# A change to a kernel

A Trainium2 kernel in Tile. Each change is traced through the code before it is run; then its result is given, and at the end why.

## The inputs

From the reference program:

~~~python
D_MODEL = 1024
BATCH = 1
SEQ = 2048
DEPTH = 1
D_MIX = D_MODEL
ATT_HEADS = 4
ATT_QK_DIM = 64
ATT_V_DIM = 128
ATT_WIDTH = ATT_HEADS * ATT_V_DIM
ATT_QK_COLS = ATT_HEADS * 2 * ATT_QK_DIM
CONV_WIDTH = D_MIX // 4
CONV_K = 3
RWKV_HEAD = 64
RWKV_WIDTH = D_MIX // 4
RWKV_HEADS = RWKV_WIDTH // RWKV_HEAD
DECAY_LORA = 64
ICLR_LORA = 64
RWKV_SHIFT_COLS = 3 * RWKV_WIDTH + DECAY_LORA + ICLR_LORA
IN_COLS = 2 * ATT_QK_COLS + 2 * ATT_WIDTH + 4 * CONV_WIDTH + RWKV_SHIFT_COLS + RWKV_WIDTH
N_BUCKETS = 32
MAX_DISTANCE = 128
Q_BLOCK = 128
NEG_INF = -1e30
NORM_EPS = 1e-6
SUBLN_EPS = 1e-5
GN_EPS = 64e-5
kernel_name = 'hybrid_diffattn_shortconv_rwkv7'
_first_inputs = setup_inputs
_narrow_inputs = setup_inputs
~~~

The reference program's inputs, by name, type and shape:

~~~text
x: float32 [1, 2048, 1024]
norm_g: float32 [1, 1024]
w_in: float32 [1, 1024, 4224]
w_out: float32 [1, 1024, 1024]
final_norm_g: float32 [1024]
rel_bias: float32 [32, 4]
lam_qk: float32 [1, 4, 64]
subln_g: float32 [1, 128]
conv_w: float32 [1, 3, 256]
rwkv_mu: float32 [1, 896]
w0: float32 [1, 256]
w_up: float32 [1, 64, 256]
a0: float32 [1, 256]
a_up: float32 [1, 64, 256]
k_k: float32 [1, 256]
k_a: float32 [1, 256]
r_k: float32 [1, 4, 64]
lnx_g: float32 [1, 256]
lnx_b: float32 [1, 256]
~~~

## The kernel

This version passes the check below. Parts that the changes do not touch are left out, as marked.

~~~python
import math
from contextlib import ExitStack
import numpy as np
import concourse.bass as bass
import concourse.bacc as _bacc
import concourse.tile as tile
from concourse import bass_utils, mybir
from concourse._compat import with_exitstack
F32 = mybir.dt.float32
F32R = mybir.dt.float32r
AF = mybir.ActivationFunctionType
ALU = mybir.AluOpType
AX = mybir.AxisListType
PSUM = bass.MemoryType.PSUM
DRAM = bass.MemoryType.DRAM
S = 2048
D = 1024
# ... lines 18 to 24 stand in the diff
BL = 16
NB = 128 // BL * NQ
NG = 128 // NB
GW = BL // NG
P = 128
NORM_EPS = 1e-6
SUBLN_EPS = 1e-5
GN_EPS = 64e-5
NEG = -1e30
PB = (16, 16)
KB_ = (4, 5)
VB_ = (4, 5)
START = (26.477, 25.0)
UNIT = (1.0, 0.894)
DELAY = (15.0, 30.0)
CDELAY = (1, 1)
VDELAY = (1, 1)
VPACE = (1.01, 1.01)
VRUSH = 1.5
OPREP = 172
SM = 16
E2 = 6
T512 = 0.216
MANUAL = True
VERBOSE = False
WRB = 1
N0 = 44
N1 = 30
N2 = 150
HL = (11.457, 4.0)
HS = 4.0
HB = 4.102
ON_ACT = (0, 0, 0, 0)
# ... lines 58 to 65 stand in the diff
LQ = (0.9, 0.5, 0.385, 3.0, 2.0)
FL = (3, 4)
# ... lines 68 to 74 stand in the diff
_o = 0
for _n, _w in (("norm_g", 8), ("conv_w", 6), ("mu", 7), ("w0", 2), ("a0", 2), ("k_k", 2), ("k_a", 2),
               ("r_k", 2), ("lnx_g", 2), ("lnx_b", 2), ("subln", 1)):
    VEC[_n] = _o
    _o += _w
NVEC = _o
def _table(cols):
    t, o = {}, 0
    for n, w in cols:
        t[n] = (o, w)
        o += w
    return t, o
CON, NCON = _table((("ident", 128), ("vmean", 1), ("ones", 1)))
CONR, NCONR = _table((("le", 64), ("lt", 64), ("scan", WR), ("hones", 2), ("bones", 128), ("cmat", 128),
                      ("eye", BL * GW), ("hmean", 2), ("id64", 64), ("hi16", 1), ("id16", 16), ("id16b", 16)))
T_Q, T_K, T_V, T_ZA, T_CB, T_CC, T_CH, T_ZC, T_RW, T_ZR = 0, 4, 8, 12, 16, 18, 20, 22, 24, 31
def host_consts():
    c, cr = np.zeros((P, NCON), np.float32), np.zeros((P, NCONR), np.float32)
# ... lines 93 to 97 left out
    put("ident", np.eye(P))
    put("le", (p[:, None] % 64) <= t[None])
    put("lt", (p[:, None] % 64) < t[None])
    put("scan", np.broadcast_to((np.arange(WR) % 64) != 0, (P, WR)))
# ... lines 102 to 105 left out
    eye = np.eye(BL).reshape(BL, NG, GW).transpose(1, 0, 2).reshape(NG, BL * GW)
# ... lines 107 to 112 left out
    put("id64", (p[:, None] % 64) == t[None])
# ... lines 114 to 128 left out
def trunk(ctx, tc, a, o, phases="RTO"):
    nc = tc.nc
    mm = nc.tensor.matmul
    dma = nc.sync.dma_start
    tt, stt, ts = nc.vector.tensor_tensor, nc.vector.scalar_tensor_tensor, nc.vector.tensor_scalar
    act, cpy = nc.scalar.activation, nc.scalar.copy
    def pool(stack, name, bufs=1, side=None, space=None):
        kw = {} if space is None else dict(space=space)
        return stack.enter_context(tc.tile_pool(name=name, bufs=bufs, side=side, reuse_waits="tile", **kw))
    cp = pool(ctx, "cp", side="left")
# ... lines 139 to 141 left out
    ps_w = pool(ctx, "ps_w", bufs=2, space=PSUM)
# ... lines 143 to 145 left out
    def pw(name):
        return ps_w.tile([P, 512], F32, name=name, tag="w")
    def pS(name):
        return ps_s.tile([P, 512], F32, name=name, tag="s")
    def pA(name):
        return ps_a.tile([P, 512], F32, name=name, tag="a")
    con = cp.tile([P, NCON], F32, name="con")
    dma(con, a["con"])
    vec = cp.tile([P, NVEC], F32, name="vec")
    dma(vec, a["vec"])
    def C(n):
        off, w = CON[n]
        return con[:, off:off + w]
    def V(n, i=0):
        return vec[:, VEC[n] + i:VEC[n] + i + 1]
    ident = C("ident")
    der = cp.tile([P, 24], F32, name="der")
    def DV(i, n=1):
        return der[:, i:i + n]
    ts(DV(0, 7), vec[:, VEC["mu"]:VEC["mu"] + 7], -1.0, 1.0, ALU.mult, ALU.add)
    ts(DV(7, 4), vec[:, VEC["w0"]:VEC["w0"] + 4], 0.5, None, ALU.mult)
    ts(DV(11, 2), vec[:, VEC["k_a"]:VEC["k_a"] + 2], 0.5, None, ALU.mult)
    ts(DV(13, 2), vec[:, VEC["k_a"]:VEC["k_a"] + 2], -0.5, 1.0, ALU.mult, ALU.add)
    ts(DV(15, 1), vec[:, VEC["subln"]:VEC["subln"] + 1], 0.5 * (1.0 - LAM_INIT), None, ALU.mult)
    mexp = cp.tile([P, 16], F32, name="mexp")
    nc.gpsimd.memset(mexp, -0.5)
    carry = cp.tile([P, 7], F32, name="carry")
# ... lines 173 to 181 stand in the diff
    pT = {}
    A = ctx.enter_context(ExitStack())
    ap = pool(A, "ap", side="left")
    def e2(n, w=CK):
        return ap.tile([P, w], F32, name=n, tag="e2", bufs=E2)
    hh = [[None] * NK, [None] * NK]
    hl = [[None] * NK, [None] * NK]
    def stats(c):
        t0 = HT + c * CK
        ss = cp.tile([P, 2, 4], F32, name=f"ss1{c}")
        for j in range(4):
            for i in range(2):
                xt = e2("xt")
                dma(xt, a["x"][t0 + j * P:t0 + (j + 1) * P, i * CK:(i + 1) * CK])
                act(xt, xt, AF.Square, accum_out=ss[:, i, j:j + 1])
        tt(ss[:, 0], ss[:, 0], ss[:, 1], ALU.add)
        ts(ss[:, 0], ss[:, 0], 1.0 / D, NORM_EPS, ALU.mult, ALU.add)
        rs = cp.tile([P, 4], F32, name=f"rs1{c}")
        nc.gpsimd.tensor_tensor(rs, ss[:, 0], mexp[:, :4], ALU.pow)
        return rs
    def scale_x(k, xk, bc, g=None):
        stt(xk, xk, V("norm_g", k) if g is None else g[:, k:k + 1], bc, ALU.mult, ALU.mult)
    def gains(pool):
        ps = pw("gn")
        mm(ps[:, 0:NK], ident, vec[:, VEC["norm_g"]:VEC["norm_g"] + NK], start=True, stop=True)
        g = pool.tile([P, NK], F32, name="gn", bufs=4)
        cpy(g, ps[:, 0:NK])
        return g
    def split_h(c, k, xk, lo):
        hh[c][k] = ap.tile([P, CK], F32R, name=f"hh{c}_{k}")
        hl[c][k] = ap.tile([P, CK], F32R, name=f"hl{c}_{k}")
        cpy(hh[c][k], xk)
        lo(hl[c][k], xk, hh[c][k].bitcast(F32), ALU.subtract)
    def spread(rs, ps=None):
        ps = pj("hbc") if ps is None else ps
        for j in range(4):
            nc.tensor.transpose(ps[:, j * P:(j + 1) * P], rs[:, j:j + 1].broadcast_to([P, P]), ident)
        bc = ap.tile([P, CK], F32, name="ccs", bufs=2)
        cpy(bc, ps)
        return bc
    def load_h0(c, pool):
        xs = []
        for k in range(NK):
            xk = pool.tile([P, CK], F32, name="x0", bufs=2 * NK)
            dma(xk, a["xT"][k * P:(k + 1) * P, c * CK:(c + 1) * CK])
            xs.append(xk)
# ... lines 228 to 230 left out
    def split0(c, xs, pool):
        for k in range(NK):
            home = ap if c else pool
            hh[c][k] = home.tile([P, CK], F32R, name=f"hh{c}_{k}" if c else f"xh{k}")
            hl[c][k] = home.tile([P, CK], F32R, name=f"hl{c}_{k}" if c else f"xl{k}")
            act(hh[c][k], xs[k], AF.Copy, scale=V("norm_g", k))
            stt(hl[c][k], xs[k], V("norm_g", k), hh[c][k].bitcast(F32), ALU.mult, ALU.subtract)
    def squares(xs, pool, add):
        acc = pool.tile([P, CK], F32, name="acc0", bufs=2)
        act(acc, xs[0], AF.Square)
        for k in range(1, NK):
            sq = pool.tile([P, CK], F32, name="sq0", bufs=3)
            act(sq, xs[k], AF.Square)
            add(acc, acc, sq, ALU.add)
        return acc
    def sums(sp, sq):
        for j in range(4):
            mm(sp[:, j:j + 1], sq[:, j * P:(j + 1) * P], C("ones"), start=True, stop=True)
    def root(c, sp):
        ss = cp.tile([P, 4], F32, name=f"ss0{c}")
        ts(ss, sp[:, 0:4], 1.0 / D, NORM_EPS, ALU.mult, ALU.add)
        rs = cp.tile([P, 4], F32, name=f"rs0{c}")
        nc.gpsimd.tensor_tensor(rs, ss, mexp[:, :4], ALU.pow)
        return rs
    def make_h1(c, rs):
        t0 = HT + c * CK
        bc = spread(rs)
        for k in range(NK):
            xk = e2("xk")
            dma(xk, a["xT"][k * P:(k + 1) * P, t0:t0 + CK])
            scale_x(k, xk, bc)
            split_h(c, k, xk, nc.gpsimd.tensor_tensor if k % 2 else tt)
    wpool = [None]
    early_w, early_r = {}, {}
    def fetch_w(ti):
        if wpool[0] is not None:
            wr = wpool[0].tile([P, NK, P], F32, name="wr0", bufs=3)
        else:
            wr = ap.tile([P, NK, P], F32, name="wr", bufs=WRB)
        dma(wr, a["wt"][ti])
        return wr
    def parts(n):
        return [slice(i * NK // n, (i + 1) * NK // n) for i in range(n)]
    def load_w(ti):
        if ti in early_w:
            return early_w.pop(ti)
        wr = early_r.pop(ti) if ti in early_r else fetch_w(ti)
        wh = ap.tile([P, NK, P], F32R, name="wh", bufs=2)
        wl = ap.tile([P, NK, P], F32R, name="wl", bufs=2)
        if wpool[0] is not None or ON_ACT[0]:
            cpy(wh, wr)
# ... lines 282 to 288 left out
    def inproj(ti, evac, chunks):
        wh, wl = load_w(ti)
        for c in chunks:
            ps = pj(f"pj{ti}_{c}")
# ... lines 293 to 295 left out
            for k in range(NK):
                for lhs, rhs in ((wh, hh), (wh, hl), (wl, hh)):
                    mm(ps, lhs[:, k], rhs[c][k], start=(n == 0), stop=(n == 3 * NK - 1))
# ... lines 299 to 305 left out
    def put(key, t):
        d = dtile("p" + "_".join(str(x) for x in key), (P, CK))
        dma(d, t)
        pT[key] = d
    def in_silu(half, ti, key, chunks):
        def ev(c, ps):
            th = e2("th")
            act(th, ps, AF.Tanh, scale=0.5)
            stt(th, th, 1.0, ps, ALU.add, ALU.mult)
            put((key, half * 2 + c), th)
        yield from inproj(ti, ev, chunks)
    def put2(key, hi, lo):
        ds = []
        for n, t in (("h", hi), ("l", lo)):
            d = dtile("p" + "_".join(str(x) for x in key) + n, (P, CK))
            dma(d, t.bitcast(F32))
            ds.append(d)
        pT[key] = ds
    def er(n):
        return ap.tile([P, CK], F32R, name=n, tag="e2", bufs=E2)
    def in_split(half, ti, key, scale, chunks):
        def ev(c, ps):
            hi, lo = er("thi"), er("tlo")
            act(hi, ps, AF.Copy, scale=scale)
            stt(lo, ps, scale, hi.bitcast(F32), ALU.mult, ALU.subtract)
            put2((key, half * 2 + c), hi, lo)
        yield from inproj(ti, ev, chunks)
    def in_v(half, h, chunks):
        def ev(c, ps):
            t = e2("t")
            cpy(t, ps)
            def turn():
                vp = pj("vp")
                for j in range(4):
                    nc.tensor.transpose(vp[:, j * P:(j + 1) * P], t[:, j * P:(j + 1) * P], ident)
                t2 = e2("t2")
                cpy(t2, vp)
                put((f"v{h}", half * 2 + c), t2)
            later.append(turn)
        yield from inproj(T_V + h, ev, chunks)
    def in_shift(half, i, chunks):
        def ev(c, ps):
            if put_off[0] is not None:
                put_off[0].append(lambda: ev2(c, ps))
            else:
                ev2(c, ps)
        def ev2(c, ps):
            raw = e2("raw", CK + 1)
            cpy(raw[:, 0:1], carry[:, i:i + 1])
            s = e2("s")
            if rscale[c] is not None:
                tt(raw[:, 1:], ps, rscale[c], ALU.mult)
                act(s, raw[:, 1:], AF.Copy, scale=DV(i))
            else:
                cpy(raw[:, 1:], ps)
                act(s, ps, AF.Copy, scale=DV(i))
            stt(s, raw[:, 0:CK], V("mu", i), s, ALU.mult, ALU.add)
            cpy(carry[:, i:i + 1], raw[:, CK:CK + 1])
            if i == 6:
                act(s[0:64], s[0:64], AF.Tanh)
            put((f"rw{i}", half * 2 + c), s)
        yield from inproj(T_RW + i, ev, chunks)
    def both(*steps):
        for c in range(2):
            for f, args in steps:
                yield from f(*args, (c,))
            yield ("chunk", c)
    def each(*steps):
        for f, args in steps:
            yield from f(*args, (0, 1))
    def rwkv_steps(half):
        return [(in_shift, (half, i)) for i in (6, 2, 0, 4, 3, 1, 5)] + \
            [(in_silu, (half, T_ZR + ct, f"zr{ct}")) for ct in range(2)]
    def att_steps(half, h):
        return [(in_split, (half, T_K + h, f"k{h}", 1.0)), (in_v, (half, h)),
                (in_split, (half, T_Q + h, f"q{h}", 0.125)), (in_silu, (half, T_ZA + h, f"za{h}"))]
    def conv_steps(half, ct):
        u, y = {}, {}
        def ev_cc(c, ps):
            y[c] = ap.tile([P, CK], F32, name="ccs", bufs=2)
            cpy(y[c], ps)
        def ev_ch(c, ps):
            u = e2("cu", CK + 2)
            cpy(u[:, 0:2], ccarry[:, ct])
            tt(u[:, 2:], y[c], ps, ALU.mult)
            cpy(ccarry[:, ct], u[:, CK:CK + 2])
            ts(y[c], u[:, 0:CK], V("conv_w", ct), None, ALU.mult)
            stt(y[c], u[:, 1:CK + 1], V("conv_w", 2 + ct), y[c], ALU.mult, ALU.add)
            stt(y[c], u[:, 2:CK + 2], V("conv_w", 4 + ct), y[c], ALU.mult, ALU.add)
        def ev_cb(c, ps):
            stt(y[c], y[c], 0.5, ps, ALU.mult, ALU.mult)
        def ev_zc(c, ps):
            th = e2("th")
            act(th, ps, AF.Tanh, scale=0.5)
            stt(th, th, 1.0, ps, ALU.add, ALU.mult)
            nc.gpsimd.tensor_tensor(th, th, y[c], ALU.mult)
            dma(mixd[4 + ct][half * 2 + c], th)
        return [(inproj, (T_CC + ct, ev_cc)), (inproj, (T_CH + ct, ev_ch)), (inproj, (T_CB + ct, ev_cb)),
                (inproj, (T_ZC + ct, ev_zc))]
    def rwkv(half, pool):
        conr = pool.tile([P, NCONR], F32, name="conr")
        dma(conr, a["conr"])
        def C(n):
            if n in CON:
                return con[:, CON[n][0]:CON[n][0] + CON[n][1]]
            off, w = CONR[n]
            return conr[:, off:off + w]
        wup = pool.tile([P, 256], F32, name="wup")
        dma(wup, a["wup"])
# ... lines 415 to 452 stand in the diff
            IPL = T("IPL")
# ... lines 454 to 498 stand in the diff
            r4 = r.rearrange("p (j e t) -> p j e t", j=NJ, e=2)
            for e in range(2):
                tt(RA[:, 1, :, 1 - e], k4[:, :, e], PL5[:, :, e, 0:64], ALU.mult)
                tt(RA[:, 0, :, 1 - e], r4[:, :, e], PL5[:, :, e, 1:65], ALU.mult)
            stt(tha, tha, 1.0, kk, ALU.add, ALU.mult)
            stt(KB[:, :, 1:3].rearrange("p j e t -> p j (e t)"), tha.rearrange("p (j n) -> p j n", j=NJ), -0.5,
# ... lines 505 to 511 stand in the diff
                Gs = [pS("G") for _ in range(2)]
                for q in range(4):
                    j, e = jj * 2 + q // 2, q % 2
                    for h in range(2):
                        mm(Gs[h][:, q * P:(q + 1) * P], KB[h * 64:h * 64 + 64, j, 2 * e:2 * e + 2],
                           RA[h * 64:h * 64 + 64, :, j, 1 - e], start=True, stop=True)
                for h in range(2):
                    G = Gs[h]
                    Gv = G.rearrange("p (j e m t) -> p j e m t", j=2, e=2, m=2)
                    q0 = h * NJ + jj * 2
                    for e in range(2):
                        nr = slice(64 * e, 64 * e + 64)
                        sr = slice(64 - 64 * e, 128 - 64 * e)
# ... lines 525 to 549 stand in the diff
            for j in range(NJ):
                nc.tensor.transpose(ap_[:, j * P:(j + 1) * P], RA[:, 1, j].rearrange("p e t -> p (e t)"), ident)
# ... lines 552 to 561 stand in the diff
                        mm(bvp[64 - 64 * e:128 - 64 * e, (j * 2 + h) * 64:(j * 2 + h + 1) * 64],
                           BB[64 * e:64 * e + 64, h * NJ + j], VU[64 * e:64 * e + 64, j * 2 + e, h * 64:h * 64 + 64],
# ... lines 564 to 579 stand in the diff
            tt(pr, U[:, :, 0:BL:2], Uf[:, 1:BL * BL:2 * BL + 2].unsqueeze(1).broadcast_to([P, BL, h2]), ALU.mult)
            tt(U[:, :, 1:BL:2], U[:, :, 1:BL:2], pr, ALU.add)
            nc.gpsimd.memset(Uf[:, 0:BL * BL:BL + 1], 1.0)
# ... lines 583 to 589 stand in the diff
                   ALU.mult)
                nc.vector.tensor_reduce(Xs[:, i:i + 2], tmp[:, :, :, 0:m], AX.X, ALU.add)
            Zs = T("Zs", (P, GW, BL))
            cpy(Zs, Xs.rearrange("p a b -> p b a"))
            zd = dr.tile([NB, BL, BL], F32, name="zd", bufs=2)
            dma(zd.rearrange("b (g c) i -> (b g) c i", c=GW), Zs)
            for r0 in range(0, P, BL):
# ... lines 597 to 609 stand in the diff
            p4, p5 = p45[:, 0:NQ * 16], p45[:, NQ * 16:NQ * 48]
            blocks = [slice(r0, r0 + 32) for r0 in range(0, P, 32)]
            yield LQ[0]
            for q in range(NQ):
                for rs in blocks:
                    c0 = rs.start % 64
                    mm(p4[rs, q * 16:(q + 1) * 16], N[rs, q, c0:c0 + 32], X[rs, q, 0:16], start=True, stop=True)
            yield LQ[0]
            stt(P0[:, :, 0:16], p4.rearrange("p (q n) -> p q n", n=16), C("hi16"),
                C("id16").unsqueeze(1).broadcast_to([P, NQ, 16]), ALU.mult, ALU.add)
            yield LQ[0]
            for q in range(NQ):
                for rs in blocks:
                    mm(p5[rs, q * 32:(q + 1) * 32], P0[rs, q], Z0[rs, q], start=True, stop=True)
            yield LQ[0]
            for i, rs in enumerate(blocks):
                c0 = rs.start % 64
                (nc.vector.tensor_copy if i % 2 == 0 else cpy)(Z[rs, :, c0:c0 + 32],
                                                               p5[rs].rearrange("p (q n) -> p q n", n=32))
            X = T("X", (P, NQ, 32), bufs=2)
            for rs in blocks[0::2]:
                nc.vector.transpose(X[rs], Z[rs, :, 0:32])
            P1 = T("P1", (P, NQ, 32))
            p45 = pw("p45")
            p4, p5 = p45[:, 0:NQ * 32], p45[:, NQ * 32:2 * NQ * 32]
            yield LQ[0]
            for q in range(NQ):
                for r0 in (0, 64):
                    up, lo = slice(r0, r0 + 32), slice(r0 + 32, r0 + 64)
                    mm(p4[lo, q * 32:(q + 1) * 32], N[up, q, 32:64], X[up, q], start=True, stop=True)
            yield LQ[0]
            cpy(P1[32:64], p4[32:64].rearrange("p (q n) -> p q n", n=32))
            nc.vector.tensor_copy(P1[96:128], p4[96:128].rearrange("p (q n) -> p q n", n=32))
            yield LQ[0]
            for q in range(NQ):
                for r0 in (0, 64):
                    up, lo = slice(r0, r0 + 32), slice(r0 + 32, r0 + 64)
                    mm(p5[up, q * 32:(q + 1) * 32], P1[lo, q], Z[lo, q, 32:64], start=True, stop=True)
            yield LQ[0]
            cpy(Z[0:32, :, 32:64], p5[0:32].rearrange("p (q n) -> p q n", n=32))
# ... lines 650 to 672 stand in the diff
                        hs, q = slice(h * 64, h * 64 + 64), h * NJ + j
                        for e in range(2):
# ... lines 675 to 687 stand in the diff
                    mm(chp[hs, c * 64:(c + 1) * 64], KBm[:, c, hs], VU[:, c, hs], start=(c == 0), stop=True,
# ... lines 689 to 712 stand in the diff
                mm(vpp[:, 2 * j:2 * j + 2], sq[:, j * P:(j + 1) * P], C("hmean"), start=True, stop=True)
            yield LQ[3]
            vsb = tiny("vsb")
# ... lines 716 to 763 stand in the diff
                    more = False
                elif x != "free":
                    yield x
            yield WAIT[1]
    def att_setup(pool):
        rel = pool.tile([32, 4], F32, name="rel")
        dma(rel, a["rel"])
        oh = pool.tile([32, 256], F32, name="oh")
        dma(oh, a["oh"])
        lt = pool.tile([P, CK], F32, name="lt", tag="sq0", bufs=3)[:, 0:256]
        dma(lt, a["lam"].broadcast_to([P, 256]))
        lt = lt.rearrange("p (a b) -> p a b", a=4)
        lq = pool.tile([P, 2, 64], F32, name="lq")
        tt(lq, lt[:, 0:4:2], lt[:, 1:4:2], ALU.mult)
        ls = pool.tile([P, 2], F32, name="ls")
        nc.vector.tensor_reduce(ls, lq, AX.X, ALU.add)
        act(ls, ls, AF.Exp)
        nlam = cp.tile([P, 1], F32, name="nlam")
        tt(nlam, ls[:, 1:2], ls[:, 0:1], ALU.subtract)
        ts(nlam, nlam, -LAM_INIT, None, ALU.add)
        bt = []
        for h in range(4):
            bp = pw("bp")
            mm(bp[:, 0:256], rel[:, h:h + 1].broadcast_to([32, P]), oh, start=True, stop=True)
            bz = pool.tile([P, 512], F32, name="bz", bufs=2)
            nc.gpsimd.memset(bz[:, 256:], NEG)
            cpy(bz[:, 0:256], bp[:, 0:256])
            bd = dtile(f"bd{h}", (P * 512,))
            dma(bd.rearrange("(p w) -> p w", p=P), bz)
            b = cp.tile([P, 256], F32, name=f"bt{h}")
            dma(b, bd[127:127 + 128 * 511].rearrange("(p w) -> p w", p=P)[:, 0:256])
            bt.append(b)
        return nlam, bt
    def attention(half, nlam, bt, pool, after=None):
        pb, kb_, vb_ = PB[half], KB_[half], VB_[half]
        nch = 2 * half + 2
        small = dict(tag="sm", bufs=SM)
        lows = [pool.tile([P, 2, 256], F32R, name=f"QL{i}") for i in range(2)]
        for x in lows:
            for m in range(2):
                os = slice(64 - m * 64, 128 - m * 64)
                nc.gpsimd.memset(x[os, m].bitcast(F32), 0.0)
        def load_k(h, kc):
            kh, kl = need(f"k{h}", kc)
            K = pool.tile([P, 2, CK], F32R, name="K", bufs=kb_)
            for m in range(2):
                ms, os = slice(m * 64, m * 64 + 64), slice(64 - m * 64, 128 - m * 64)
                dma(K[ms, m].bitcast(F32), kh[ms])
                dma(K[os, m].bitcast(F32), kl[ms])
            return K
        def load_v(h, kc):
            Vt = pool.tile([P, CK], F32, name="V", bufs=vb_)
            dma(Vt, need(f"v{h}", kc))
            return Vt
        def load_q(h, pr):
            qc, qo = half * 2 + pr // 2, (pr % 2) * 256
            qh, ql = need(f"q{h}", qc)
            QH = pool.tile([P, 2, 256], F32R, name="QH", bufs=2)
            QL = lows[(h * 4 + pr) % 2]
            for m in range(2):
                ms = slice(m * 64, m * 64 + 64)
                for d in range(2):
                    dma(QH[d * 64:d * 64 + 64, m].bitcast(F32), qh[ms, qo:qo + 256])
                dma(QL[ms, m].bitcast(F32), ql[ms, qo:qo + 256])
            return QH, QL
        class Ahead:
            def __init__(self, load, keys, bufs, there):
                self.load, self.keys, self.bufs, self.have, self.next, self.freed = load, keys, bufs, {}, 0, 0
                self.there = there
            def get(self, key):
                while key not in self.have:
                    self.more(1, True)
                return self.have[key]
            def more(self, n=99, force=False):
                while n and self.next < len(self.keys) and self.next - self.freed < self.bufs:
                    k = self.keys[self.next]
# ... lines 840 to 842 left out
                    self.next += 1
# ... lines 844 to 847 left out
        Qs = Ahead(load_q, [(h, pr) for h in range(4) for pr in range(4)], 2,
                   lambda h, pr: (f"q{h}", half * 2 + pr // 2))
        live = [0]
        def scores(t):
            QH, QL = Qs.get((t["h"], t["pr"]))
            h, i, off = t["h"], t["i"], t["qi"] * P
            nm = t["nm"] = pool.tile([P, 2, 4], F32, name="nm", **small)
# ... lines 855 to 857 left out
            for g, (g0, gw) in enumerate(t["groups"]):
                K = Ks.get((h, g))
                for m in range(2):
                    s = pS("S")
                    sw = max(gw, 256)
                    mm(s[:, 0:sw], QH[:, m, off:off + P], K[:, m, 0:sw], start=True, stop=False)
                    mm(s[:, 0:sw], QL[:, m, off:off + P], K[:, m, 0:sw], start=False, stop=True)
                    lo, hi = max(b0, g0), g0 + gw
                    if hi > lo:
                        bo = lo - (i - 1) * P
                        tt(s[:, lo - g0:gw], s[:, lo - g0:gw], bt[h][:, bo:bo + hi - lo], ALU.add)
                    nc.vector.tensor_reduce(nm[:, m, g:g + 1], s[:, 0:gw], AX.X, ALU.max, negate=True)
                    p = pool.tile([P, CK], F32, name="P", bufs=pb)
                    live[0] += 1
                    act(p[:, 0:gw], s[:, 0:gw], AF.Exp, bias=nm[:, m, g:g + 1], accum_out=l[:, m, g:g + 1])
                    pt[m, g] = p
                    yield
        def combine(t):
            nm, l, pt, groups = t["nm"], t["l"], t["pt"], t["groups"]
            ng = len(groups)
# ... lines 878 to 912 left out
        def values(t0, t1):
# ... lines 914 to 921 left out
            prev = []
# ... lines 923 to 951 left out
            sq = pool.tile([P, 256], F32, name="osq", bufs=2)
            act(sq, ob, AF.Square)
            tails.append(finish(h, pr, ob, sq, zs))
        def finish(h, pr, ob, sq, zs):
            for _ in range(FL[0]):
                yield
            vp = pw("ovp")
# ... lines 959 to 984 left out
        state = dict(wait=0, credit=0.0)
# ... lines 986 to 1046 left out
    def out_setup(n):
        W = {"h": [], "l": []}
# ... lines 1049 to 1062 left out
    def out_prep(i):
        t0 = i * P
        mr = ap.tile([P, NK, P], F32, name="wr", bufs=WRB)
# ... lines 1066 to 1165 left out
    def need(*key):
        while key not in pT:
            assert pull()
        return pT[key]
# ... lines 1170 to 1183 left out
    with tc.tile_pool(name="st", bufs=1, side="right", reuse_waits="tile") as sp:
# ... lines 1185 to 1243 left out
        for n, _ in enumerate(each(*r[R0C + 2:])):
# ... lines 1245 to 1247 left out
    with tc.tile_pool(name="r0", bufs=1, side="right", reuse_waits="tile") as bp:
# ... lines 1249 to 1265 left out
def layout(inp):
# ... lines 1267 to 1277 left out
    wup = np.ascontiguousarray(np.concatenate([f["w_up"][0], f["a_up"][0]], 0))
    con, conr = host_consts()
    return dict(x=x, xT=np.ascontiguousarray(x.T), wt=wt, vec=vec, wup=wup, con=con, conr=conr, oh=host_onehot(),
                wo=np.ascontiguousarray(f["w_out"][0]), fg=np.ascontiguousarray(f["final_norm_g"]),
                rel=np.ascontiguousarray(f["rel_bias"]), lam=np.ascontiguousarray(f["lam_qk"][0].reshape(1, 256)))
# ... lines 1283 to 1297 left out
~~~

## The check

Each version is built for the chip and then run in the instruction-level simulator with its race detector on. The run must end, and the outputs must be finite and agree with the reference within bounds. A version can fail by a data race, a semaphore race, a deadlock, NaN or inf, wrong values, a read of memory that it has not written, or a refusal by the build. The simulator fills memory that was never written with NaN and refuses most reads of bytes that still belong to an earlier tile. Tile gives a tile its slot at its first write; tiles of one tag take their slots in the order in which the code first writes them, while other ready work may be reordered; a deadlock over slots is found when the kernel is built.

## Change 1, to the kernel above

~~~diff
--- before.py
+++ after.py
@@ -18,7 +18,7 @@
 HT = 1024
 CK = 512
 NK = 8
-NJ = 2
+NJ = 4
 NQ = 2 * NJ
 NC = 2 * NJ
 WR = 128 * NJ
@@ -58,8 +58,7 @@
 LAG = 2
 OSC = 1
 PS = ((1, 0), (1, 1, 1, 1))
-WAIT = (1.91, 2.0)
-XSTEP = (1, 1)
+WAIT = (8.0, 6.0)
 XH = 0.5
 HC = 2.656
 HG = 2.047
@@ -68,7 +67,7 @@
 R0C = 6
 R1C = 1
 OWE = 13.468
-SCALE = (0.6, 1.0, 0.55, 1.0)
+SCALE = (1.2, 1.0, 1.1, 1.0)
 LAM_INIT = 0.8 - 0.6 * math.exp(0.0)
 CDEC = -0.5 * math.exp(-0.5)
 VEC = {}
@@ -173,9 +172,8 @@
     nc.gpsimd.memset(carry, 0.0)
     ccarry = cp.tile([P, 2, 2], F32, name="ccarry")
     nc.gpsimd.memset(ccarry, 0.0)
-    sst = [cp.tile([P, 64], F32, name=f"sst{ct}") for ct in range(2)]
-    for ct in range(2):
-        nc.gpsimd.memset(sst[ct], 0.0)
+    sst = cp.tile([P, 2, 64], F32, name="sst")
+    nc.gpsimd.memset(sst, 0.0)
     def dtile(name, shape):
         return dr.tile(list(shape), F32, name=name)
     mixd = [[dtile(f"mx{k}_{i}", (P, 256 if k < 4 else 512)) for i in range(8 if k < 4 else 4)] for k in range(8)]
@@ -415,38 +413,41 @@
         rko = pool.tile([P, 2, P], F32, name="rko")
         for ct in range(2):
             ts(rko[:, ct], C("bones"), V("r_k", ct), None, ALU.mult)
-        mats = []
-        for i in range(2):
-            m = {}
-            for n, w in (("N", 64), ("Z", 64), ("Z0", 32)):
-                m[n] = pool.tile([P, NQ, w], F32, name=f"{n}{i}")
-            for n in ("Z", "Z0"):
-                nc.gpsimd.memset(m[n], 0.0)
-            mats.append(m)
+        N = pool.tile([P, NQ, 64], F32, name="N")
+        Z = pool.tile([P, NQ, 64], F32, name="Z")
+        Z0 = pool.tile([P, NQ, 32], F32, name="Z0")
+        for x in (Z, Z0):
+            nc.gpsimd.memset(x, 0.0)
         P0 = pool.tile([P, NQ, 32], F32, name="P0")
         nc.gpsimd.tensor_copy(P0[:, :, 16:32], C("id16b").unsqueeze(1).broadcast_to([P, NQ, 16]))
+        UW = WR // 2
+        cols = [slice(u * UW, (u + 1) * UW) for u in range(2)]
         def T(n, shape=(P, WR), bufs=1):
             return pool.tile(list(shape), F32, name=n, tag=n, bufs=bufs)
         def tiny(n, w=NC, bufs=4):
             return pool.tile([P, w], F32, name=n, tag=n, bufs=bufs)
-        def early(s, n, g, ct):
-            gc, o0 = half * 2 + g * WR // CK, g * WR % CK
+        def early(s, g):
+            gc, o0 = half * 2 + g * UW // CK, g * UW % CK
             ld = {}
-            for nm, i in (("r", ct), ("k", 2 + ct), ("v", 4 + ct), ("thw", 6)):
-                ld[nm] = T("in_" + nm, bufs=2)
-                dma(ld[nm], need(f"rw{i}", gc)[:, o0:o0 + WR])
-            r, k, v, thw = (ld[nm] for nm in ("r", "k", "v", "thw"))
-            yield HL[0] if n == 0 else HL[1]
-            lw = pw("lw")[:, 0:WR]
-            mm(lw, wup[0:64, ct * P:(ct + 1) * P], thw[0:64], start=True, stop=True)
-            la = pw("la")[:, 0:WR]
-            mm(la, wup[64:128, ct * P:(ct + 1) * P], thw[64:128], start=True, stop=True)
+            for nm, i in (("r", 0), ("k", 2), ("v", 4)):
+                ld[nm] = T("in_" + nm)
+                for u in range(2):
+                    dma(ld[nm][:, cols[u]], need(f"rw{i + u}", gc)[:, o0:o0 + UW])
+            thw = T("in_thw", (P, UW))
+            dma(thw, need("rw6", gc)[:, o0:o0 + UW])
+            r, k, v = (ld[nm] for nm in ("r", "k", "v"))
+            yield HL[0] if g == 0 else HL[1]
+            lw, la = pw("lw"), pw("la")
+            for u in range(2):
+                mm(lw[:, cols[u]], wup[0:64, u * P:(u + 1) * P], thw[0:64], start=True, stop=True)
+                mm(la[:, cols[u]], wup[64:128, u * P:(u + 1) * P], thw[64:128], start=True, stop=True)
             yield 1.0
-            th1 = T("e1", bufs=2)
-            act(th1, lw, AF.Tanh, scale=0.5, bias=DV(7 + ct))
+            th1 = T("e1")
+            for u in range(2):
+                act(th1[:, cols[u]], lw[:, cols[u]], AF.Tanh, scale=0.5, bias=DV(7 + u))
             ts(th1, th1, 1.0, None, ALU.add)
-            cs = T("e2_", bufs=2)
-            nc.vector.tensor_tensor_scan(cs, C("scan")[:, 0:WR], th1, 0.0, ALU.mult, ALU.add)
+            cs = T("e2_")
+            nc.vector.tensor_tensor_scan(cs, C("scan"), th1, 0.0, ALU.mult, ALU.add)
             PL = T("PL", (P, NC, 65))
             nc.gpsimd.memset(PL[:, :, 0:1], 1.0)
             act(PL[:, :, 1:], cs.rearrange("p (c t) -> p c t", c=NC), AF.Exp, scale=CDEC)
@@ -454,45 +455,48 @@
             act(IPL, cs, AF.Exp, scale=-CDEC)
             PC = tiny("PC")
             cpy(PC, PL[:, :, 64])
-            tha = T("tha")
-            act(tha, la, AF.Tanh, scale=0.5, bias=DV(9 + ct))
-            kp = T("kp")
-            ts(kp, tha, DV(11 + ct), DV(13 + ct), ALU.mult, ALU.add)
+            tha, kp, kk = T("tha"), T("kp"), T("kk")
+            for u in range(2):
+                act(tha[:, cols[u]], la[:, cols[u]], AF.Tanh, scale=0.5, bias=DV(9 + u))
+                ts(kk[:, cols[u]], k[:, cols[u]], V("k_k", u), None, ALU.mult)
+            sq = T("e1")
+            act(sq, kk, AF.Square)
+            for u in range(2):
+                ts(kp[:, cols[u]], tha[:, cols[u]], DV(11 + u), DV(13 + u), ALU.mult, ALU.add)
             tt(kp, kp, k, ALU.mult)
-            kk = T("kk")
-            ts(kk, k, V("k_k", ct), None, ALU.mult)
-            sq = T("e1", bufs=2)
-            act(sq, kk, AF.Square)
             yield HS
             ssp = pw("ssp")
             for j in range(NJ):
                 mm(ssp[:, 2 * j:2 * j + 2], sq[:, j * P:(j + 1) * P], C("hones"), start=True, stop=True)
             rk = T("rk")
-            nc.gpsimd.tensor_tensor(rk, r, kp, ALU.mult)
+            for u in range(2):
+                nc.gpsimd.tensor_tensor(rk[:, cols[u]], r[:, cols[u]], kp[:, cols[u]], ALU.mult)
             yield HB
             ssb = tiny("ssb")
             ts(ssb, ssp[:, 0:NC], 1e-24, None, ALU.max)
             rn = tiny("rn")
             nc.gpsimd.tensor_tensor(rn, ssb, mexp[:, 0:NC], ALU.pow)
-            rnb = T("e2_", (P, NC, 64), bufs=2)
-            nc.gpsimd.tensor_scalar(rnb, rn.unsqueeze(2).broadcast_to([P, NC, 64]), 1.0, 1.0, ALU.mult, ALU.mult)
+            rnb = T("e2_")
+            rnb3 = rnb.rearrange("p (c t) -> p c t", c=NC)
+            for u in range(2):
+                cu = slice(u * NC // 2, (u + 1) * NC // 2)
+                nc.gpsimd.tensor_scalar(rnb3[:, cu], rn[:, cu].unsqueeze(2).broadcast_to([P, NC // 2, 64]), 1.0, 1.0,
+                                        ALU.mult, ALU.mult)
             yield HC
-            bc2 = pw("bc2")
-            bcp, bop = bc2[:, 0:WR], bc2[:, WR:2 * WR]
+            bcp, bop = pw("bcp"), pw("bop")
             for j in range(NJ):
-                nc.tensor.transpose(bcp[:, j * P:(j + 1) * P], rnb[:, 2 * j:2 * j + 2].rearrange("p a b -> p (a b)"),
-                                    ident)
-            mm(bop, rko[:, ct], rk, start=True, stop=True)
+                nc.tensor.transpose(bcp[:, j * P:(j + 1) * P], rnb[:, j * P:(j + 1) * P], ident)
+            for u in range(2):
+                mm(bop[:, cols[u]], rko[:, u], rk[:, cols[u]], start=True, stop=True)
             yield 1.0
             tt(kk, kk, bcp, ALU.mult)
             bv = T("bv", bufs=2)
             tt(bv, bop, v, ALU.mult)
-            s.update(n=n, ct=ct, gc=gc, o0=o0, r=r, v=v, PL=PL, IPL=IPL, PC=PC, tha=tha, kp=kp, kk=kk, bv=bv,
-                     **mats[n % 2])
+            s.update(gc=gc, o0=o0, r=r, v=v, PL=PL, IPL=IPL, PC=PC, tha=tha, kp=kp, kk=kk, bv=bv)
             yield 0.5
         def scores(s):
-            r, v, PL, IPL, tha, kp, kk, N = (s[n] for n in ("r", "v", "PL", "IPL", "tha", "kp", "kk", "N"))
-            RA = T("RA", (P, 2, NJ, 2, 64), bufs=2)
+            r, v, PL, IPL, tha, kp, kk = (s[n] for n in ("r", "v", "PL", "IPL", "tha", "kp", "kk"))
+            RA = T("RA", (P, 2, NJ, 2, 64))
             KB = T("KB", (P, NJ, 4, 64))
             PL5 = PL.rearrange("p (j e) t -> p j e t", e=2)
             k4 = kk.rearrange("p (j e t) -> p j e t", j=NJ, e=2)
@@ -505,7 +509,7 @@
                 IPL.rearrange("p (j n) -> p j n", j=NJ), ALU.mult, ALU.mult)
             tt(KB[:, :, 0:4:3], kp.rearrange("p (j e t) -> p j e t", j=NJ, e=2),
                IPL.rearrange("p (j e t) -> p j e t", j=NJ, e=2), ALU.mult)
-            DE = T("DE", (P, NQ, 2, 64), bufs=2)
+            DE = T("DE", (P, NQ, 2, 64))
             BB = T("BB", (P, NQ, 64))
             yield HG
             for jj in range(NJ // 2):
@@ -525,25 +529,26 @@
                         lt = C("lt").unsqueeze(1).broadcast_to([P, 2, 64])
                         tt(N[sr, q0:q0 + 2], Gv[sr, :, e, 1], lt[sr], ALU.mult)
                         tt(BB[nr, q0:q0 + 2], Gv[nr, :, e, 1], lt[nr], ALU.mult)
-                    yield 1.0
+                    if h == 1:
+                        yield 1.0
                     tt(DE[:, q0:q0 + 2].rearrange("p j e t -> p (j e) t"),
                        G.rearrange("p (q m t) -> p q m t", q=4, m=2)[:, :, 0],
                        C("le").unsqueeze(1).broadcast_to([P, 4, 64]), ALU.mult)
-            U = T("U", (P, BL, BL), bufs=2)
+            U = T("U", (P, BL, BL))
             ud = dr.tile([NB, BL, BL], F32, name="ud", bufs=2)
             for r0 in (*range(64, 128, BL), *range(0, 64, BL)):
                 c0, q0 = r0 % 64, r0 // BL * NQ
                 dma(ud[q0:q0 + NQ].rearrange("q s t -> s q t"), N[r0:r0 + BL, :, c0:c0 + BL])
             for cg in range(NG):
                 dma(U[cg:P:NG], ud)
-            s["U"] = U
+            inverse(U)
             KBt = T("KBt", (P, NC, P))
-            nc.gpsimd.tensor_tensor(KBt, KB.rearrange("p j (e m) t -> p (j e) (m t)", e=2),
-                                    PL[:, :, 64:65].broadcast_to([P, NC, P]), ALU.mult)
-            VU = T("VU", (P, NC, P), bufs=2)
+            for j in range(NJ):
+                nc.gpsimd.tensor_tensor(KBt[:, 2 * j:2 * j + 2], KB[:, j].rearrange("p (e m) t -> p e (m t)", e=2),
+                                        PL[:, 2 * j:2 * j + 2, 64:65].broadcast_to([P, 2, P]), ALU.mult)
+            VU = T("VU", (P, NC, P))
             VU4 = VU.rearrange("p (j e) n -> p j e n", e=2)
-            vap = pw("vap")
-            vp, ap_ = vap[:, 0:WR], vap[:, WR:2 * WR]
+            vp, ap_ = pw("vp"), pw("ap")
             for j in range(NJ):
                 mm(vp[:, j * P:(j + 1) * P], v[:, j * P:(j + 1) * P], C("cmat"), start=True, stop=True)
             vp3 = vp.rearrange("p (j n) -> p j n", j=NJ)
@@ -552,10 +557,10 @@
             yield 0.7
             cpy(VU4[0:64, :, 0], vp3[0:64])
             cpy(VU4[64:128, :, 1], vp3[64:128])
-            AB = T("AB", (P, NJ, 2, 2, 64), bufs=2)
+            AB = T("AB", (P, NJ, 2, 2, 64))
             yield 0.7
             cpy(AB[:, :, :, 0], ap_.rearrange("p (j h t) -> p j h t", j=NJ, h=2))
-            bvp = pw("bvp")[:, 0:WR]
+            bvp = pw("bvp")
             for j in range(NJ):
                 for h in range(2):
                     for e in range(2):
@@ -564,16 +569,15 @@
                            start=True, stop=True)
             yield 1.0
             cpy(AB[:, :, :, 1], bvp.rearrange("p (j h t) -> p j h t", j=NJ, h=2))
-            KBm = T("KBm", (P, NC, P), bufs=2)
+            KBm = T("KBm", (P, NC, P))
             for i in range(NC // 4):
                 tp = pS("tp")
                 for j in range(4):
                     nc.tensor.transpose(tp[:, j * P:(j + 1) * P], KBt[:, i * 4 + j], ident)
+                cpy(KBm[:, i * 4:i * 4 + 4].rearrange("p a b -> p (a b)"), tp)
                 yield 0.7
-                cpy(KBm[:, i * 4:i * 4 + 4].rearrange("p a b -> p (a b)"), tp)
             s.update(RA=RA, DE=DE, VU=VU, VU4=VU4, AB=AB, KBm=KBm)
-        def inverse(s):
-            U, Z0 = s["U"], s["Z0"]
+        def inverse(U):
             h2 = BL // 2
             pr = T("U2", (P, BL, h2))
             Uf = U.rearrange("p s t -> p (s t)")
@@ -583,7 +587,7 @@
             Xs = T("Xs", (P, BL, GW))
             cpy(Xs, C("eye").rearrange("p (a b) -> p a b", a=BL))
             for i in range(0, BL, 2):
-                tmp = T("tmpx", (P, 2, GW, BL), bufs=1)
+                tmp = T("tmpx", (P, 2, GW, BL))
                 m = i + 2
                 tt(tmp[:, :, :, 0:m], U[:, 0:m, i:i + 2].rearrange("p j r -> p r j").unsqueeze(2).broadcast_to(
                     [P, 2, GW, m]), Xs[:, 0:m].rearrange("p j c -> p c j").unsqueeze(1).broadcast_to([P, 2, GW, m]),
@@ -597,13 +601,16 @@
                 c0, q0 = r0 % 32, r0 // BL * NQ
                 dma(Z0[r0:r0 + BL, :, c0:c0 + BL], zd[q0:q0 + NQ].rearrange("q c i -> c q i"))
         def late(s):
-            ct, gc, o0, N, Z, Z0 = (s[n] for n in ("ct", "gc", "o0", "N", "Z", "Z0"))
+            gc, o0 = s["gc"], s["o0"]
             RA, DE, VU, VU4, AB, KBm = (s[n] for n in ("RA", "DE", "VU", "VU4", "AB", "KBm"))
-            z = T("in_z", bufs=2)
-            dma(z, need(f"zr{ct}", gc)[:, o0:o0 + WR])
+            z = T("in_z")
+            for u in range(2):
+                dma(z[:, cols[u]], need(f"zr{u}", gc)[:, o0:o0 + UW])
             dP = T("dP", (P, NC, 64))
-            nc.gpsimd.tensor_tensor(dP, C("id64").unsqueeze(1).broadcast_to([P, NC, 64]),
-                                    s["PC"].unsqueeze(2).broadcast_to([P, NC, 64]), ALU.mult)
+            for u in range(2):
+                cu = slice(u * NC // 2, (u + 1) * NC // 2)
+                nc.gpsimd.tensor_tensor(dP[:, cu], C("id64").unsqueeze(1).broadcast_to([P, NC // 2, 64]),
+                                        s["PC"][:, cu].unsqueeze(2).broadcast_to([P, NC // 2, 64]), ALU.mult)
             X = T("X", (P, NQ, 32), bufs=2)
             nc.vector.transpose(X, Z0)
             p45 = pw("p45")
@@ -650,23 +657,23 @@
             nc.vector.tensor_copy(Z[64:96, :, 32:64], p5[64:96].rearrange("p (q n) -> p q n", n=32))
             yield LQ[0]
             W = T("W", (P, NQ, 64))
-            wu = pS("wu")
+            VU5 = VU4.rearrange("p j e (h n) -> p h j e n", h=2)
+            wus = [pS("wu") for _ in range(2)]
             for h in range(2):
                 for j in range(NJ):
                     for hs in (slice(0, 64), slice(64, 128)):
-                        mm(wu[hs, (h * NJ + j) * P:(h * NJ + j + 1) * P], Z[hs, h * NJ + j], AB[hs, j, h], start=True,
-                           stop=True)
+                        mm(wus[h][hs, j * P:(j + 1) * P], Z[hs, h * NJ + j], AB[hs, j, h], start=True, stop=True)
             yield LQ[0]
-            cpy(W, wu.rearrange("p (q m n) -> p q m n", q=NQ, m=2)[:, :, 0])
-            wu5 = wu.rearrange("p (h j m n) -> p h j m n", h=2, j=NJ, m=2)
-            VU5 = VU4.rearrange("p j e (h n) -> p h j e n", h=2)
-            nc.vector.tensor_copy(VU5[0:64, :, :, 1], wu5[0:64, :, :, 1])
-            nc.vector.tensor_copy(VU5[64:128, :, :, 0], wu5[64:128, :, :, 1])
+            for h in range(2):
+                wu4 = wus[h].rearrange("p (j m n) -> p j m n", j=NJ, m=2)
+                cpy(W[:, h * NJ:(h + 1) * NJ], wu4[:, :, 0])
+                nc.vector.tensor_copy(VU5[0:64, h, :, 1], wu4[0:64, :, 1])
+                nc.vector.tensor_copy(VU5[64:128, h, :, 0], wu4[64:128, :, 1])
             dP4 = dP.rearrange("p (j e) n -> p j e n", e=2)
             yield LQ[1]
             M = T("M", (P, NJ, 2, 64))
             RW = T("RW", (P, NJ, 2, 64))
-            mrs = [pS("mr")[:, 0:2 * WR // 2] for _ in range(2)]
+            mrs = [pS("mr") for _ in range(2)]
             for j in range(NJ):
                 for what in range(2):
                     for h in range(2):
@@ -675,13 +682,8 @@
                             sr = slice(64 - 64 * e, 128 - 64 * e)
                             mm(mrs[e][hs, (what * NJ + j) * 64:(what * NJ + j) * 64 + 64], W[sr, q],
                                DE[sr, q, e] if what else KBm[sr, j * 2 + e, hs], start=True, stop=True)
-            yield 2 * LQ[1]
-            for e in range(2):
-                mr4 = mrs[e].rearrange("p (m j n) -> p m j n", m=2, j=NJ)
-                tt(M[:, :, e], mr4[:, 0], dP4[:, :, e], ALU.add)
-                tt(RW[:, :, e], mr4[:, 1], RA[:, 0, :, 1 - e], ALU.add)
             chp = pA("chp")
-            yp = pw("yp")[:, 0:WR]
+            yp = pw("yp")
             for c in range(NC):
                 for h in range(2):
                     hs = slice(h * 64, h * 64 + 64)
@@ -689,24 +691,35 @@
                        skip_group_check=True)
                     mm(yp[hs, c * 64:(c + 1) * 64], VU[:, c, hs], DE[:, h * NJ + c // 2, c % 2], start=(c == 0),
                        stop=True, skip_group_check=True)
-            Ss = T("Ss", (P, NC, 64))
+            yield 2 * LQ[1]
+            for e in range(2):
+                mr4 = mrs[e].rearrange("p (m j n) -> p m j n", m=2, j=NJ)
+                tt(M[:, :, e], mr4[:, 0], dP4[:, :, e], ALU.add)
+                tt(RW[:, :, e], mr4[:, 1], RA[:, 0, :, 1 - e], ALU.add)
+            Ss = T("Ss", (P, 2, NC // 2, 64))
+            chp4 = chp.rearrange("p (u c n) -> p u c n", u=2, n=64)
             yield "free"
-            for c in range(NC):
-                prev = sst[ct] if c == 0 else Ss[:, c]
-                for h in range(2):
-                    hs = slice(h * 64, h * 64 + 64)
-                    mm(chp[hs, c * 64:(c + 1) * 64], M[hs, c // 2, c % 2], prev[hs], start=False, stop=True,
-                       skip_group_check=True)
-                cpy(sst[ct] if c == NC - 1 else Ss[:, c + 1], chp[:, c * 64:(c + 1) * 64])
-                for h in range(2):
-                    hs = slice(h * 64, h * 64 + 64)
-                    mm(yp[hs, c * 64:(c + 1) * 64], prev[hs], RW[hs, c // 2, c % 2], start=False, stop=True,
-                       skip_group_check=True)
+            for c in range(NC // 2):
+                prev = sst if c == 0 else Ss[:, :, c]
+                for u in range(2):
+                    k = u * NC // 2 + c
+                    for h in range(2):
+                        hs = slice(h * 64, h * 64 + 64)
+                        mm(chp[hs, k * 64:(k + 1) * 64], M[hs, k // 2, k % 2], prev[hs, u], start=False, stop=True,
+                           skip_group_check=True)
+                cpy(sst if c == NC // 2 - 1 else Ss[:, :, c + 1], chp4[:, :, c])
+                for u in range(2):
+                    k = u * NC // 2 + c
+                    for h in range(2):
+                        hs = slice(h * 64, h * 64 + 64)
+                        mm(yp[hs, k * 64:(k + 1) * 64], prev[hs, u], RW[hs, k // 2, k % 2], start=False, stop=True,
+                           skip_group_check=True)
                 yield LQ[2]
-            Y = T("Y", bufs=2)
-            sq = T("sqy", bufs=2)
+            Y = T("Y")
+            sq = T("sqy")
             act(sq, yp, AF.Square)
-            act(Y, yp, AF.Copy, scale=V("lnx_g", ct))
+            for u in range(2):
+                act(Y[:, cols[u]], yp[:, cols[u]], AF.Copy, scale=V("lnx_g", u))
             yield LQ[0]
             vpp = pw("vpp")
             for j in range(NJ):
@@ -716,48 +729,50 @@
             ts(vsb, vpp[:, 0:NC], GN_EPS, None, ALU.add)
             rv = tiny("rv")
             nc.gpsimd.tensor_tensor(rv, vsb, mexp[:, 0:NC], ALU.pow)
-            rvb = T("sqy", (P, NC, 64), bufs=2)
-            nc.gpsimd.tensor_scalar(rvb, rv.unsqueeze(2).broadcast_to([P, NC, 64]), 1.0, 1.0, ALU.mult, ALU.mult)
+            rvb = T("sqy")
+            rvb3 = rvb.rearrange("p (c t) -> p c t", c=NC)
+            for u in range(2):
+                cu = slice(u * NC // 2, (u + 1) * NC // 2)
+                nc.gpsimd.tensor_scalar(rvb3[:, cu], rv[:, cu].unsqueeze(2).broadcast_to([P, NC // 2, 64]), 1.0, 1.0,
+                                        ALU.mult, ALU.mult)
             yield LQ[4]
-            bcp = pw("bcp2")[:, 0:WR]
+            bcp = pw("bcp2")
             for j in range(NJ):
-                nc.tensor.transpose(bcp[:, j * P:(j + 1) * P], rvb[:, 2 * j:2 * j + 2].rearrange("p a b -> p (a b)"),
-                                    ident)
+                nc.tensor.transpose(bcp[:, j * P:(j + 1) * P], rvb[:, j * P:(j + 1) * P], ident)
             yield LQ[1]
             tt(Y, Y, bcp, ALU.mult)
-            stt(Y, Y, V("lnx_b", ct), s["bv"], ALU.add, ALU.add)
+            for u in range(2):
+                stt(Y[:, cols[u]], Y[:, cols[u]], V("lnx_b", u), s["bv"][:, cols[u]], ALU.add, ALU.add)
             stt(Y, Y, 0.5, z, ALU.mult, ALU.mult)
-            dma(mixd[6 + ct][gc][:, o0:o0 + WR], Y)
-        units = [(g, ct) for g in range(HT // WR) for ct in range(2)]
-        st = [dict() for _ in units]
+            for u in range(2):
+                dma(mixd[6 + u][gc][:, o0:o0 + UW], Y[:, cols[u]])
+        groups = range(HT // UW)
+        st = [dict() for _ in groups]
         def chain(n):
-            if n < len(units):
-                yield from early(st[n], n, *units[n])
+            if n < len(st):
+                yield from early(st[n], n)
                 yield "free"
                 yield from scores(st[n])
-                inverse(st[n])
-        for n in range(2):
-            for f in chain(n):
-                if f != "free":
-                    yield f
+        for f in chain(0):
+            if f != "free":
+                yield f
         yield WAIT[0]
-        for n in range(len(units)):
-            lt, nx = late(st[n]), chain(n + 2)
+        for n in groups:
+            lt, nx = late(st[n]), chain(n + 1)
             free, more, held = False, True, False
             for f in lt:
                 if f == "free":
                     free = True
                     continue
+                if more and (free or not held):
+                    x = next(nx, None)
+                    if x is None:
+                        more = False
+                    elif x == "free":
+                        held = True
+                    else:
+                        f += x * XH
                 yield f
-                for _ in range(XSTEP[1 if free else 0]):
-                    if more and (free or not held):
-                        x = next(nx, None)
-                        if x is None:
-                            more = False
-                        elif x == "free":
-                            held = True
-                        else:
-                            yield x * XH
             while more:
                 x = next(nx, None)
                 if x is None:
~~~

### Trace

1. Hunks in order.
- Constants: `NJ` 2→4, so NQ=8, NC=8, WR=512, NB=64, NG=2, GW=8. `WAIT` and `SCALE` are retuned and `XSTEP` goes.
- `sst` becomes one `[P, 2, 64]` tile.
- `early`: both channel tiles sit side by side in 512 columns (`cols`), `mats` is replaced by single N/Z/Z0, and tags in_*, e1, e2_ drop to one slot.
- `early`, second part: `lw`, `la`, `bcp` and `bop` take a full bank each.
- `scores`: RA, DE, U, VU, AB, KBm drop to one slot, `inverse(U)` is called inside, `vp` and `ap_` take a bank each.
- `inverse`: the argument changes.
- `late`: two `wus` banks, full `mrs`, the yp/chp loop before M/RW, a scan of four steps over both u.
- Driver: lookahead one instead of two.

2. Shapes. UW=256, so `groups` is range(4); gc = half*2 + g*256//512 and o0 is 0 or 256. For g=3, gc is half*2+1 and o0=256. Loads use `rw{i+u}` for i=0,2,4, covering rw0 to rw5. Chunk k is u*4+c, so chunks 0–3 are u=0. `C("scan")` is WR=512 wide with a zero at every multiple of 64, so the scan restarts at column 256, where u changes. `mexp[:, 0:NC]` reads 8 of 16 columns.

3. Inverse geometry. `ud` holds 64 blocks. `U[cg:P:NG]` puts block b on partition 2b+cg, and `zd.rearrange("b (g c) i -> (b g) c i", c=GW)` reads partition 2b+g with c of width 8: the same order. `eye` is 16*8=128 wide, as CONR allows. The replication over partitions in `host_consts` is left out. `q0 = r0 // BL * NQ` peaks at 7*8=56, and 56+8=64 fits NB. The tmp operands are [P,2,8,m] on both sides.

4. Do the PSUM columns fit? First p45: 128 + 256 = 384. Second: 256 + 256 = 512, exactly a bank. `wus[h]`: 4*128. `mrs`: (1*4+3)*64+64 = 512. `chp` and `yp`: 8*64 = 512. Every tile fits 512 fp32.

5. Accumulation flags. `chp` starts only at c=0, once for partitions 0–63 and once for 64–127. The Trainium skill's PSUM page says the start clears the bank's bits over the quadrants written, so the two h halves do not disturb each other. Chunks 1 to 7 then overwrite clear columns, and the recurrence adds with start=False. TensorE matmuls complete in program order by the tensor engine page; no second start touches the bank.

6. Row tiles sharing a bank. `mrs[e]` has fixed rows `sr`, `Gs[h]` fixed rows h, and `wus` rows hs go to outputs hs. `lw` uses rows 0–63 and `la` rows 64–127, in separate tiles. No pair of row tiles meets in one bank and quadrant.

7. Recurrence by hand. c=0: prev=`sst`, k=0 and 4, the copy moves `chp4[:, :, 0]` to `Ss[:, :, 1]`, then yp reads `sst`. c=2: prev=`Ss[:, :, 2]`, written at c=1. c=3: prev=`Ss[:, :, 3]`, and the copy goes to `sst`. `Ss[:, :, 0]` is never written and never read. `M[hs, k // 2, k % 2]` matches `M[:, :, e]` with k=2j+e.

8. Can single-slot tags collide? RA, DE, VU, AB and KBm of group n are last read by the wus, mrs, yp, chp and RW lines, all above `yield "free"`. `chain(n+1)` yields "free" after `early`, and `if more and (free or not held)` stops it there, so scores(n+1) is traced after those reads. N, Z0 and Z obey the same gate: `late` reads N and Z0 well before "free", and `inverse(U)` rewrites Z0 inside scores. Tile's tracked WAR dependencies follow this trace order.

9. What does early(n+1) overlap? It runs against late(n), whose leftovers are PC (tiny, 4 slots), bv (2 slots) and z. The inputs r, v, PL, IPL, tha, kp, kk were consumed by scores(n), which finished tracing earlier. bv is written at n+1 while bv(n) lives; two slots suffice, since n+2 starts after late(n) ends.

10. Reused tags. e1: th1 is last read by the scan, then `sq = T("e1")` is written. e2_: cs is read by both Exp lines before rnb is written. sqy: sq feeds vpp, and rvb follows rv, which depends on vpp. Each first write has its predecessor's reads already in code order.

11. Slot cycle in tag "w", two slots? The loop writes lw u0, la u0, lw u1, la u1. Suppose p45 holds one slot. la then waits for a slot; lw's u1 matmul and its Tanh need no la, and p45 releases through stt, P0, p5 and the Z copies, none needing a later w tile. Other ready work may pass the blocked la matmul, so there is no cycle.

12. Later, yp stays held through the recurrence while vp, ap_ and bvp pass through the other slot. vp releases by the VU copies, whose slot frees after the yp matmuls already traced; yp needs only M, RW, Ss and sst. bcp releases by `tt(kk, kk, bcp)` without bop. The bank counts of ps_s and ps_a are left out; `wus` needs no more at once than `mrs` and `Gs` already ask.

13. Operands. VU5[0:64, h, :, 1] and wu4[0:64, :, 1] are both [64,4,64]. PSUM readers are ScalarE or VectorE with one PSUM input each; the split Pool ops on rk, rnb3, dP, KBt and rvb3 take SBUF only. KB[:, j] rearranges to [P,2,128], equal to the KBt slice.

14. Names. `mats`, `units`, `s["U"]` and `s["ct"]` have no remaining printed reader; XSTEP's one printed reader is removed. `inverse` is defined before any chain runs. N, Z, Z0 are closures: Z and Z0 are memset first, and N is written for both `sr` halves and all q0 (0, 2, 4, 6) before its reads, on the column block that DMA and matmuls use. `need` now asks for rw1, rw3 and rw5 earlier; pull()'s body is left out, though the half-0 steps left over are `r[R0C + 2:]`, the zr1 step only.

15. Space. The rwkv pool in bytes: constants and rko 6548, N/Z/Z0/P0 6144, inputs 7168, e1/e2_ 4096, PL/IPL 4128, tha/kp/kk 6144, rk and bv 6144, RA/KB/DE/BB 14336, U 1024, KBt/VU/AB/KBm 16384, inverse 2560, z/dP/X/P1 7168, W/M/RW/Ss 8192, Y/sqy 4096, tiny 640. The sum is 94772, about 20 KiB more than before. Printed ap tiles come to near 102600 (32 split tiles of 2048, weights, e2, ccs) and cp to about 5700, giving some 203000 against about 208 KiB usable. Some lines that open pools and allocate tiles are left out, so the full total cannot be formed; this is the main open risk.

16. Weighing. The riskiest new access is scores(n+1) rewriting single N, Z0, RA and VU under late(n); the `held` gate with RW placed above `yield "free"` closes it. Layout, flags and slot cycles close as well. Left open are the space total and the unprinted eye replication. The forecast is that the check is met.

Verdict before the run: it passes the check (chance of passing: 76 in 100).

### Result

The version deadlocked.

~~~text
DeadlockException: Deadlock detected!
Tile in_z_2571 (needed by I-2572, InstDMACopy from kernel.py::608) is waiting for a slot of tag 'in_z' (without tag= or offset=, a tile's tag is its name) of pool 'r0' (bufs=1); all of that tag's slots are held by in_z_1775.
Tile in_thw_2589 (needed by I-2590, InstDMACopy from kernel.py::437) is waiting for a slot of tag 'in_thw' (without tag= or offset=, a tile's tag is its name) of pool 'r0' (bufs=1); all of that tag's slots are held by in_thw_1793.
Tile in_k_2583 (needed by I-2584, InstDMACopy from kernel.py::435) is waiting for a slot of tag 'in_k' (without tag= or offset=, a tile's tag is its name) of pool 'r0' (bufs=1); all of that tag's slots are held by in_k_1787.
Tile in_r_2580 (needed by I-2581, InstDMACopy from kernel.py::435) is waiting for a slot of tag 'in_r' (without tag= or offset=, a tile's tag is its name) of pool 'r0' (bufs=1); all of that tag's slots are held by in_r_1784.
Tile PL_2679 (needed by I-2680, InstMemset from kernel.py::452) is waiting for a slot of tag 'PL' (without tag= or offset=, a tile's tag is its name) of pool 'r0' (bufs=1); all of that tag's slots are held by PL_1877.
Tile in_v_2586 (needed by I-2587, InstDMACopy from kernel.py::435) is waiting for a slot of tag 'in_v' (without tag= or offset=, a tile's tag is its name) of pool 'r0' (bufs=1); all of that tag's slots are held by in_v_1790.
Tile Xs_3172 (needed by I-3173, InstTensorCopy from kernel.py::588) is waiting for a slot of tag 'Xs' (without tag= or offset=, a tile's tag is its name) of pool 'r0' (bufs=1); all of that tag's slots are held by Xs_2342.
Tile la_1857 (needed by I-1859, InstMatmult from kernel.py::443) is waiting for a slot of tag 'w' of pool 'ps_w' (bufs=2); all of that tag's slots are held by lw_1856, p45_1783.
[cut]
~~~

## Trying a fix

The message, cut at its end, has I-1859, the first `la` matmul, waiting for a slot of tag 'w' while `lw_1856` and `p45_1783` hold both. `p45_1783` is the first p45 of `late(0)`: its p4 matmuls are traced before `lw, la = pw("lw"), pw("la")`, its p5 matmuls after it. The merged loop writes lw u0, la u0, lw u1, la u1. So with TensorE work kept in traced order, the u=1 half of `lw` stands behind the blocked `la`, its Tanh cannot run, and p5 stands behind `la` too. Neither slot comes free. Step 11 let later matmuls pass `la`; the message speaks against that. The other printed lines likely follow from this stall. A repair must finish `lw` before `la` is first written, as before the change; a third bank is not needed.

~~~diff
--- before.py
+++ after.py
@@ -441,4 +441,5 @@
             for u in range(2):
                 mm(lw[:, cols[u]], wup[0:64, u * P:(u + 1) * P], thw[0:64], start=True, stop=True)
+            for u in range(2):
                 mm(la[:, cols[u]], wup[64:128, u * P:(u + 1) * P], thw[64:128], start=True, stop=True)
             yield 1.0
~~~

Both Tanh lines on `lw` now depend only on matmuls ahead of `la`, so the slot frees while p45 stays held. The similar pair bcp/bop already fills `bcp` first and frees it through `tt(kk, kk, bcp)`. vp/ap_ is traced after the last scan step, so yp can drain. Gs and mrs interleave as before the change. No count or space changes; the SBUF total and left-out bank counts remain the risk. Chance of passing: 77 in 100.

The patched version passed the check.

The pass bears out the `lw`/`la` order as the fault and shows that no third bank is needed; it was not a run on a chip. The patch cures the fault: `lw` is complete before `la` starts. It adds no wait and gives up only the pairing of both matmuls per `u`; the lookahead and the full-bank tiles stay. The same space and the bcp/bop and vp/ap_ pairs passed unchanged. The try's "must finish `lw` before `la` is first written" is too strict: releasing `p45` without a matmul behind `la` would free a slot as well.

## Why change 1 failed

A slot comes free only when every access to its tile is done, and, with TensorE work kept in traced order, a matmul traced behind a blocked first write on TensorE does not help. The message and the pass bear this out for the scheduler; the Trainium skill's tensor engine page states program order only for matmuls on the chip. Before the change each of the two tiles took one matmul, so the first was complete before the second asked for a slot.

On a chip. The build stops while the instructions are being ordered, so no program exists and nothing reaches a chip.

The trace in hindsight. Step 11 went wrong. It found the right tag and wrote out the matmul order, then said, truly of the data, that "lw's u1 matmul and its Tanh need no la" and assumed that "Other ready work may pass the blocked la matmul". Data dependence was checked and queue position was not, although step 5 had itself relied on matmuls keeping program order.

The claim that p45 releases with "none needing a later w tile" is true of the data but does not free the slot. Stepping the driver by hand shows why: the first `yield LQ[0]` draws the input loads, the second draws the `lw`/`la` loop, and the `p5` matmuls come only after the third.

Step 14 says that only the zr1 step is left over; that rests on `r`, whose definition is not printed. Step 15's open space total is settled by the patched version, which allocates the same tiles and passed. Step 12 is right about how `bcp` and `vp` are released, and each is completely written before its partner starts. Its first sentence is wrong: `vp` and `ap_` are drawn by the fourth `yield LQ[2]`, after the last `yp` matmul of the recurrence, and `bvp` comes later still. Step 16's "slot cycles close as well" repeats the error of step 11.

To carry over. When a split interleaves matmuls into two tiles of one PSUM tag, list them in TensorE order and assume that another live tile holds a slot. With TensorE work kept in traced order, at least one of the two slots must be released without a matmul that stands behind the second tile's first write; in the patched version `lw` is, while the `p5` matmuls still stand behind `la`.
